# A change to a kernel

A Trainium2 kernel in Tile. Each change is traced through the code before it is run; then its result is given, and at the end why.

## The inputs

From the reference program:

~~~python
D_MODEL = 2048
BATCH = 1
SEQ = 256
DEPTH = 1
CHUNK = 64
Q_BLOCK = 128
EPS = 1e-6
MLA_HEADS = 8
MLA_Q_RANK = 512
MLA_KV_RANK = 512
MLA_NOPE = 128
MLA_ROPE = 64
MLA_V = 128
ROPE_THETA = 10000.0
MLA_WIDTH = MLA_HEADS * MLA_V
GLA_HEADS = 4
GLA_DK = 128
GLA_DV = 256
GLA_GATE_RANK = 16
GLA_GATE_NORMALIZER = 16.0
GLA_KEY = GLA_HEADS * GLA_DK
GLA_VAL = GLA_HEADS * GLA_DV
D_FF = 5632
N_MOD = 9
IN_SPLITS = (MLA_Q_RANK, MLA_KV_RANK, MLA_ROPE,
             GLA_KEY, GLA_KEY, GLA_VAL,
             GLA_GATE_RANK, GLA_VAL,
             D_MODEL, D_MODEL)
D_IN = sum(IN_SPLITS)
kernel_name = 'hybrid_mla_gla_macaron_adaln'
~~~

The reference program's inputs, by name, type and shape:

~~~text
x: float32 [1, 256, 2048]
c: float32 [1, 2048]
positions: int32 [1, 256]
w_ada: float32 [1, 2048, 18432]
b_ada: float32 [1, 18432]
g_ffn1: float32 [1, 2048]
w1_a: float32 [1, 2048, 5632]
w3_a: float32 [1, 2048, 5632]
w2_a: float32 [1, 5632, 2048]
g_mix: float32 [1, 2048]
w_in: float32 [1, 2048, 8272]
g_q_lat: float32 [1, 512]
w_uq: float32 [1, 512, 1536]
g_qn: float32 [1, 128]
g_qr: float32 [1, 64]
g_kv_lat: float32 [1, 512]
w_ukv: float32 [1, 512, 2048]
g_kn: float32 [1, 128]
g_kr: float32 [1, 64]
w_gk_up: float32 [1, 16, 512]
b_gk: float32 [1, 512]
g_gla: float32 [1, 256]
w_proj_a: float32 [1, 1024, 2048]
w_proj_b: float32 [1, 1024, 2048]
w_out: float32 [1, 2048, 2048]
g_ffn2: float32 [1, 2048]
w1_b: float32 [1, 2048, 5632]
w3_b: float32 [1, 2048, 5632]
w2_b: float32 [1, 5632, 2048]
g_final: float32 [1, 2048]
~~~

## The kernel

This version passes the check below. Parts that the changes do not touch are left out, as marked.

~~~python
import math
from contextlib import ExitStack, nullcontext
import numpy as np
import concourse.bass as bass
import concourse.tile as tile
from concourse import mybir
from concourse._compat import with_exitstack
F32 = mybir.dt.float32
F32R = mybir.dt.float32r
I32 = mybir.dt.int32
AF = mybir.ActivationFunctionType
ALU = mybir.AluOpType
AX = mybir.AxisListType
PSUM = bass.MemoryType.PSUM
P = 128
D = 2048
S = 256
TB = 2
KT = D // P
DFF = 5632
NC_FF = DFF // 512
H = 8
EPS = 1e-6
NEG = -3.0e38
MAGIC = 1.5 * 2.0 ** 23
INV2PI = [float.fromhex(v) for v in
# ... lines 27 to 32 stand in the diff
    PE, ACT, DVE, POOL, SP = nc.tensor, nc.scalar, nc.vector, nc.gpsimd, nc.sync
    const = ctx.enter_context(tc.tile_pool(name="const", bufs=1))
    wk = ctx.enter_context(tc.tile_pool(name="wk", bufs=2, reuse_waits="tile"))
    raws = ctx.enter_context(tc.tile_pool(name="raws", bufs=3, reuse_waits="tile"))
    hl = ctx.enter_context(tc.tile_pool(name="hl", bufs=6, reuse_waits="tile"))
    hTp = ctx.enter_context(tc.tile_pool(name="hTp", bufs=1, reuse_waits="tile"))
    psA = ctx.enter_context(tc.tile_pool(name="psA", bufs=2, space=PSUM, reuse_waits="tile"))
    psB = ctx.enter_context(tc.tile_pool(name="psB", bufs=4, space=PSUM, reuse_waits="tile"))
    def bank(name):
        return psB.tile([P, 512], F32, tag="bank", name=name)
    def acc_tile(name):
        return psA.tile([P, TB, 512], F32, tag="acc", name=name)
    def wkA(name):
        return wk.tile([P, 1024], F32, tag="wA", name=name)
# ... lines 47 to 55 stand in the diff
    rows = const.tile([P, 160], F32, name="rows")
    posi = const.tile([P, TB], I32, name="posi")
    ab = [const.tile([P, 2 * KT], F32, name=f"ab{i}") for i in range(3)]
    def rstd_of(dst, ss, n, width):
        t = wk.tile([P, 16], F32, tag="st", name="var", bufs=4)
        DVE.tensor_scalar(t[:, :width], ss, scalar1=1.0 / n, scalar2=EPS, op0=ALU.mult, op1=ALU.add)
        POOL.tensor_tensor(dst, t[:, :width], mhalf[:, :width], op=ALU.pow)
    def load_unit(ap, width=2048, pool=None):
        raw = pool() if pool else raws.tile([P, 2048], F32, tag="raw", name="raw")
        SP.dma_start(raw[:, :width], ap)
        return raw
    last_cast = [None]
    def split_raw(raw, src_cols, n):
        res = []
        per = max(1, (src_cols // n) // 2)
        k = 0
        while k * n < src_cols:
            w = min(per * n, src_cols - k * n)
            wh = hl.tile([P, 1024], F32R, tag="wh", name="wh")
            wl = hl.tile([P, 1024], F32R, tag="wl", name="wl")
            src = raw[:, k * n:k * n + w]
            last_cast[0] = ACT.copy(wh[:, :w], src)
            DVE.tensor_tensor(wl[:, :w], src, wh[:, :w].bitcast(F32), op=ALU.subtract)
            for q in range(w // n):
                res.append((wh[:, q * n:(q + 1) * n], wl[:, q * n:(q + 1) * n]))
            k += w // n
        return res
    def unit_parts(ap, nkt, n):
        return split_raw(load_unit(ap, nkt * n), nkt * n, n)
    def mm3(out, xh, xl, wh, wl, start, stop):
        PE.matmul(out, xh, wh, start=start, stop=False)
        PE.matmul(out, xh, wl, start=False, stop=False)
        PE.matmul(out, xl, wh, start=False, stop=stop)
    rate = [0.0, 0.0]
    def gemm(acc, units, n=512, tbm=None, mid=None, hook=None):
        total = sum(u[1] for u in units)
        tbm = tbm or (0, 0)
        i = 0
        held = []
        def run(tb, parts, i, xs, k0):
            for j, (wh, wl) in enumerate(parts):
                xh, xl = xs(k0 + j, tb)
                out = acc[tb][:, :n] if isinstance(acc, list) else acc[:, tb, :n]
                mm3(out, xh, xl, wh, wl, start=(i + j == 0), stop=(i + j == total - 1))
        for ui, (ap, nkt, k0, xs) in enumerate(units):
            if hook and ui in hook:
                hook[ui]()
            parts = unit_parts(ap, nkt, n)
            if tbm[0] <= ui < tbm[1]:
                held.append((parts, i, xs, k0))
                run(0, *held[-1])
                if ui == tbm[1] - 1:
                    if mid:
                        mid()
                    for h in held:
                        run(1, *h)
            else:
                for j, part in enumerate(parts):
                    if hook and j > 0 and ui + j / nkt in hook:
                        hook[ui + j / nkt]()
                    for tb in range(TB):
                        run(tb, [part], i + j, xs, k0 + j)
            i += nkt
            rate[1] += rate[0]
            while rate[1] >= 1.0:
                fill(1)
                rate[1] -= 1.0
        if hook and len(units) in hook:
            hook[len(units)]()
    ada_q = []
    ada_done = set()
    def ada_unit(c_bc, j, kt, pool=None):
        ada_done.add((j, kt))
        raw = load_unit(a["w_ada"][j, kt], pool=pool)
        dst = mod[:, j * 16 + kt:j * 16 + kt + 1]
        DVE.scalar_tensor_tensor(out=raw, in0=raw, scalar=1.0, in1=c_bc, op0=ALU.mult,
                                 op1=ALU.mult, accum_out=dst)
    def fill(k):
        while k > 0 and ada_q:
            ada_q.pop(0)()
            k -= 1
    def need(j, kt):
        while (j, kt) not in ada_done:
            fill(1)
# ... lines 140 to 166 stand in the diff
        need(3 * i, hi - 1)
        need(3 * i + 1, hi - 1)
        t = wk.tile([P, 16], F32, tag="st", name="modt", bufs=4)
        w = hi - lo
        DVE.tensor_tensor(ab[i][:, KT + lo:KT + hi], mod[:, sh + lo:sh + hi],
                          cols[:, C_BADA + sh + lo:C_BADA + sh + hi], op=ALU.add)
        DVE.tensor_tensor(t[:, :w], mod[:, sc + lo:sc + hi],
                          cols[:, C_BADA + sc + lo:C_BADA + sc + hi], op=ALU.add)
        DVE.scalar_tensor_tensor(out=ab[i][:, lo:hi], in0=t[:, :w], scalar=1.0,
                                 in1=cols[:, c_g + lo:c_g + hi], op0=ALU.add, op1=ALU.mult)
    def gate_rows(pool, i, scale, name):
        j = 3 * i + 2
        g = pool.tile([P, D], F32, tag="ring", name=name)
        have = set()
        def cols_of(kg):
            if kg not in have:
                have.add(kg)
                need(j, kg * 4 + 3)
                col = wk.tile([P, 16], F32, tag="st", name="gcol", bufs=4)
                k0 = j * 16 + kg * 4
                DVE.tensor_tensor(col[:, 0:4], mod[:, k0:k0 + 4],
                                  cols[:, C_BADA + k0:C_BADA + k0 + 4], op=ALU.add)
                if scale != 1.0:
                    DVE.tensor_scalar(col[:, 0:4], col[:, 0:4], scalar1=scale, scalar2=None, op0=ALU.mult)
                ps = bank("gate_ps")
                PE.transpose(ps[:4, :P], col[:, 0:4], ident)
                row = wk.tile([4, P], F32, tag="grow", name="gate_row", bufs=1)
                ACT.copy(row, ps[:4, :P])
                dst = a["scratch"][i, kg * 512:(kg + 1) * 512]
                POOL.dma_start(dst.rearrange("(k n) -> k n", k=4), row)
                POOL.dma_start(g[:, kg * 512:(kg + 1) * 512],
                               dst.rearrange("(o n) -> o n", o=1).to_broadcast([P, 512]))
            return g[:, kg * 512:(kg + 1) * 512]
        return cols_of
    ss_t = const.tile([P, TB, 4], F32, name="ss_t")
    rs_t = const.tile([P, TB], F32, name="rs_t")
    def sumsq_chunk(tb, n, eng=ACT):
        j = wkA("junk")
        xv, acc = x_sb[:, tb, n * 512:(n + 1) * 512], ss_t[:, tb, n:n + 1]
        if eng is ACT:
            ACT.activation(j[:, :512], xv, AF.Square, accum_out=acc)
        else:
            DVE.scalar_tensor_tensor(out=j[:, :512], in0=xv, scalar=1.0, in1=xv, op0=ALU.mult,
                                     op1=ALU.mult, accum_out=acc)
    def finish_rstd(tb):
        t = wk.tile([P, 16], F32, tag="st", name="ssum", bufs=4)
        DVE.tensor_reduce(t[:, 0:1], ss_t[:, tb, 0:3], axis=AX.X, op=ALU.add)
        DVE.tensor_scalar(t[:, 1:2], t[:, 0:1], scalar1=1.0 / D, scalar2=EPS, op0=ALU.mult, op1=ALU.add)
        DVE.tensor_scalar(t[:, 2:3], ss_t[:, tb, 3:4], scalar1=1.0 / D, scalar2=t[:, 1:2],
                          op0=ALU.mult, op1=ALU.add)
        POOL.tensor_tensor(rs_t[:, tb:tb + 1], t[:, 2:3], mhalf[:, 0:1], op=ALU.pow)
    def new_hT_tb(tb):
        return (hTp.tile([P, KT, P], F32R, tag=f"hTh{tb}", name="hTh"),
                hTp.tile([P, KT, P], F32R, tag=f"hTl{tb}", name="hTl"))
    def next_hT(i):
        hT = []
        def then(tb):
            hT.append(new_hT_tb(tb))
            for kg in range(4):
                with tc.high_priority() if kg == 0 else nullcontext():
                    norm_T(hT, i, tb, kg * 4, 4)
        return hT, then
    def new_hT():
        return [new_hT_tb(tb) for tb in range(TB)]
    def xs_of(hT):
# ... lines 232 to 244 stand in the diff
        hf = wkB("hf")
        for k in range(nk):
            kt = k0 + k
            o, s_ = hf[:, k * P:(k + 1) * P], ps[:, k * P:(k + 1) * P]
            if k % 2 == 0 and not early:
                DVE.tensor_scalar(o, s_, scalar1=ab[i][:, kt:kt + 1],
                                  scalar2=ab[i][:, KT + kt:KT + kt + 1], op0=ALU.mult, op1=ALU.add)
            else:
                ACT.activation(o, s_, AF.Identity, scale=ab[i][:, kt:kt + 1],
                               bias=ab[i][:, KT + kt:KT + kt + 1])
        hi = hT[tb][0][:, k0:k0 + nk, :]
        lo = hT[tb][1][:, k0:k0 + nk, :]
        hv = hf[:, :w].rearrange("p (k t) -> p k t", k=nk)
        ACT.copy(hi, hv)
        DVE.tensor_tensor(lo, hv, hi.bitcast(F32), op=ALU.subtract)
    def ffn_act(acc1, acc3):
        s = wkA("silu")
        sv = s.rearrange("p (t n) -> p t n", t=TB)
        ACT.activation(sv, acc1, AF.Silu)
        g = wkB("gact")
        DVE.tensor_tensor(g.rearrange("p (t n) -> p t n", t=TB), acc3, sv, op=ALU.mult)
        return g
    def ffn_gT(g, ring, name):
        gT = ring.tile([P, 2, 4, S], F32R, tag="ring", name=name)
        for kk in range(2):
            ps = bank("gT_ps")
            for k in range(2):
                for tb in range(TB):
                    c0 = tb * 512 + (kk * 2 + k) * P
                    PE.transpose(ps[:, k * S + tb * P:k * S + (tb + 1) * P], g[:, c0:c0 + P], ident)
            pv = ps.rearrange("p (k t) -> p k t", k=2)
            hi = gT[:, 0, kk * 2:kk * 2 + 2, :]
            ACT.copy(hi, pv)
            DVE.tensor_tensor(gT[:, 1, kk * 2:kk * 2 + 2, :], pv, hi.bitcast(F32), op=ALU.subtract)
        return gT
    def resid(acc, g, n, tbs, tail=False, then=None):
        with tc.high_priority() if tail and n == 3 else nullcontext():
            resid_ops(acc, g, n, tbs, tail)
# ... lines 283 to 285 left out
    def resid_ops(acc, g, n, tbs, tail):
        nt = len(tbs)
        t = wkA("res")
        tv = t[:, :nt * 512].rearrange("p (t n) -> p t n", t=nt)
        av = acc[tbs[0]].unsqueeze(1) if nt == 1 else acc
        DVE.tensor_tensor(tv, av, g(n).unsqueeze(1).broadcast_to([P, nt, 512]), op=ALU.mult)
        xv = x_sb[:, tbs[0]:tbs[0] + nt, n * 512:(n + 1) * 512]
        DVE.tensor_tensor(xv, xv, tv, op=ALU.add)
        for tb in tbs if tail else ():
            sumsq_chunk(tb, n)
            if n == 3:
                finish_rstd(tb)
    def add_product(units, g, n, tail, then, tbm, hook=None):
        g(n)
        if tail and n == 3:
            y = [bank("y0"), bank("y1")]
            gemm(y, units, tbm=tbm, mid=lambda: resid(y, g, n, [0], True, then))
            resid(y, g, n, [1], True, then)
        else:
            y = acc_tile("y")
            gemm(y, units, hook=hook)
            resid(y, g, n, [0, 1], tail)
    def ffn_down(w2, chunks, gTs, flush, g, tail, after=None, then=None):
        def xs_g(i):
            return lambda k, tb: (gTs[i][:, 0, k, tb * P:(tb + 1) * P],
                                  gTs[i][:, 1, k, tb * P:(tb + 1) * P])
        for n in range(4):
            add_product([(w2[c, n], 4, 0, xs_g(i)) for i, c in enumerate(chunks)], g, n, tail, then,
                        (len(chunks) - 3, len(chunks)), hook={2: flush} if n == 0 else None)
            if after:
                after(n)
    def up_units(w, c, xs):
        return [(w[kg, c], 4, kg * 4, xs) for kg in range(4)]
    def ffn_up(w1, w3, chunks, ring, xs, first=False):
        gTs, late = [], []
        def flush():
            while late:
                gTs.append(ffn_gT(late.pop(0), ring, "gT"))
        for c in chunks:
            a1 = acc_tile("a1")
            gemm(a1, up_units(w1, c, xs), tbm=(0, 3) if first and c == chunks[0] else None)
            flush()
            a3 = acc_tile("a3")
# ... lines 329 to 527 stand in the diff
            ACT.dma_start(rows[:, 0:128], a["rows"][:, 0:128].to_broadcast([P, 128]))
            ACT.dma_start(rows[:, 128:160], a["freq"].to_broadcast([P, 32]))
        rate[0] = RATE
        g_row = gate_rows(f1r, 0, 0.5, "ga1")
        ffn_down(a["w2_a"], list(range(NPRO)), gTs, lambda: gTs.append(ffn_gT(g_of.pop(NPRO - 1), f1r, "gT")), g_row, False)
        chunks = range(NPRO, NC_FF)
        gTs, flush = ffn_up(a["w1_a"], a["w3_a"], chunks, f1r, xs)
        mod_cols(1, 0, 16, C_GMX)
        hT, then = next_hT(1)
        ffn_down(a["w2_a"], list(chunks), gTs, flush, g_row, True, after=lambda n: fill(1000 if n == 2 else 0),
                 then=then)
        rate[0] = 0.0
    xs = xs_of(hT)
    def parts_T(dst_hi, dst_lo, src):
        ACT.copy(dst_hi, src)
        DVE.tensor_tensor(dst_lo, src, dst_hi.bitcast(F32), op=ALU.subtract)
    def v3(t, n=512):
        return t.rearrange("p (t n) -> p t n", t=TB)[:, :, :n]
    win = a["w_in"]
    def in_units(i):
        return [(win[kg, i], 4, kg * 4, xs) for kg in range(4)]
    I_KV, I_GA, I_GO, I_H, I_GB = 0, 1, 5, 7, 11
    with tc.tile_pool(name="mx", bufs=1, reuse_waits="tile") as mx:
# ... lines 551 to 553 left out
        with tc.tile_pool(name="mla", bufs=1, reuse_waits="tile") as ml:
            posf = ml.tile([P, TB], F32, name="posf")
            DVE.tensor_copy(posf, posi)
            scr = wkA("scr")
            part = lambda i: scr[:, i * 64:(i + 1) * 64]
            ang = part(0)
# ... lines 560 to 564 left out
            a2 = part(1)
            DVE.tensor_tensor(a2, ang, a1r.bitcast(F32), op=ALU.subtract)
            turn, tx, tr = part(2), part(3), part(4)
            def frac(dst, src):
                DVE.tensor_scalar(tr, src, scalar1=MAGIC, scalar2=None, op0=ALU.add)
                DVE.tensor_scalar(tr, tr, scalar1=-MAGIC, scalar2=None, op0=ALU.add)
                DVE.tensor_tensor(dst, src, tr, op=ALU.subtract)
# ... lines 572 to 574 left out
            for i, (src, j) in enumerate(terms):
# ... lines 576 to 580 left out
                else:
                    DVE.tensor_tensor(turn, turn, tx, op=ALU.add)
            frac(turn, turn)
            tbv = lambda t: t.rearrange("p (t f) -> p t f", t=TB)
            sn, cs, nsn = tbv(part(5)), tbv(part(6)), tbv(part(7))
            def sin_of(dst):
# ... lines 587 to 589 left out
                ACT.activation(dst.rearrange("p t f -> p (t f)"), tx, AF.Sin)
            sin_of(sn)
            DVE.tensor_scalar(turn, turn, scalar1=0.25, scalar2=None, op0=ALU.add)
# ... lines 593 to 595 left out
            scale = 192.0 ** -0.5
            gq = part(8)
            DVE.tensor_scalar(gq, rows[:, 0:64], scalar1=scale, scalar2=None, op0=ALU.mult)
            tabs = []
            for g in (gq, rows[:, 64:128]):
# ... lines 601 to 608 left out
                tabs.append((ta, tb_))
            gqk = ml.tile([P, 1], F32, name="gqk")
            DVE.scalar_tensor_tensor(out=gqk, in0=cols[:, C_GQN:C_GQN + 1], scalar=scale,
                                     in1=cols[:, C_GKN:C_GKN + 1], op0=ALU.mult, op1=ALU.mult)
            def latent(parts, c_g, name):
                junk = wkA("junk")
                ss = wk.tile([P, 16], F32, tag="st", name="lss", bufs=4)
                rs = ml.tile([P, TB], F32, tag="lrs", name="lrs", bufs=2)
# ... lines 617 to 629 left out
                def finish():
                    for kk in range(2):
# ... lines 632 to 638 left out
                        for k in range(2):
                            kt = kk * 2 + k
# ... lines 641 to 646 left out
            acc = acc_tile("lat")
# ... lines 648 to 650 left out
            for u in range(8):
                if u == 2:
                    kv_done()
                for j, (wh, wl) in enumerate(unit_parts(a["w_qc"][u], 2, 592)):
                    k = u * 2 + j
                    for tb in range(TB):
                        xh, xl = xs(k, tb)
# ... lines 658 to 672 left out
            kss = wk.tile([P, 16], F32, tag="st", name="kss", bufs=4)
# ... lines 674 to 694 left out
            def gate_a(n, hook):
                acc = acc_tile("ga")
# ... lines 697 to 699 left out
            def mla_pair(hp, k_hook):
# ... lines 701 to 708 left out
                kss = wk.tile([P, 16], F32, tag="st", name="kss", bufs=4)
                DVE.tensor_reduce(kss[:, 0:4], sk[:, :512].rearrange("p (g d) -> p g d", g=4),
                                  axis=AX.X, op=ALU.add)
# ... lines 712 to 721 left out
                st = {}
                def queries(hook):
# ... lines 724 to 728 left out
                    qss = wk.tile([P, 16], F32, tag="st", name="qss", bufs=4)
                    for tb in range(TB):
                        DVE.tensor_reduce(qss[:, tb * 2:tb * 2 + 2],
                                          sqv[:, tb, 0:256].rearrange("p (h d) -> p h d", h=2),
                                          axis=AX.X, op=ALU.add)
                        DVE.tensor_reduce(qss[:, 4 + tb * 2:6 + tb * 2],
                                          sqv[:, tb, 256:384].rearrange("p (h d) -> p h d", h=2),
                                          axis=AX.X, op=ALU.add)
# ... lines 737 to 757 left out
                def keys_T():
                    st["k"] = ml.tile([P, 2, S], F32, tag="kT", name="kT")
                    ACT.copy(flat(st["k"]), tr("kT_ps", kn, P))
                def queries_T():
                    st["q"] = ml.tile([P, 2, S], F32, tag="qT", name="qT")
# ... lines 763 to 776 left out
                        mxs = wk.tile([P, 16], F32, tag="st", name="mxs", bufs=4)
# ... lines 778 to 808 left out
            for hp in range(1, 4):
                parts = mla_pair(hp, {0: probs_T, 1: outputs})
# ... lines 811 to 816 left out
        for n in range(4):
            acc = acc_tile("pa")
# ... lines 819 to 822 left out
        with tc.tile_pool(name="late", bufs=1, reuse_waits="tile") as lt, ExitStack() as ctx2:
            c_bc = load_c(lt)
# ... lines 825 to 828 left out
            with tc.tile_pool(name="gla", bufs=1, reuse_waits="tile") as gl:
# ... lines 830 to 864 left out
                def gla_head(h, hook):
# ... lines 866 to 891 left out
                    st = gl.tile([P, 3, 256], F32, tag="st3", name="st3")
# ... lines 893 to 928 left out
                        gss = wk.tile([P, 16], F32, tag="st", name="gss", bufs=4)
# ... lines 930 to 956 left out
                def gate_b(n, hook=None):
                    acc = acc_tile("gb")
# ... lines 959 to 962 left out
                def proj_b(n, sb):
                    acc = acc_tile("pb")
# ... lines 965 to 974 left out
            mT = new_hT()
            def merge_T(kg):
                for tb in range(TB):
                    ps = bank("mT_ps")
                    for k in range(4):
                        PE.transpose(ps[:, k * P:(k + 1) * P],
                                     m_sb[:, tb, (kg * 4 + k) * P:(kg * 4 + k + 1) * P], ident)
                    parts_T(mT[tb][0][:, kg * 4:kg * 4 + 4, :], mT[tb][1][:, kg * 4:kg * 4 + 4, :],
# ... lines 983 to 988 left out
            lt2 = ctx2.enter_context(tc.tile_pool(name="late2", bufs=1, reuse_waits="tile"))
            g_row = gate_rows(lt2, 1, 1.0, "ga2")
            hT, then = next_hT(2)
            for n in range(4):
                if n == 3:
                    fill(1000)
                    mod_cols(2, 0, 16, C_GF2)
                add_product([(a["w_out"][kg, n], 4, kg * 4, xs_of(mT)) for kg in range(4)],
                            g_row, n, True, then, (1, 4), hook={1: lambda: merge_T(3)} if n == 0 else None)
            rate[0] = 0.0
    with tc.tile_pool(name="f2", bufs=1, reuse_waits="tile") as f2, \
            tc.tile_pool(name="f2r", bufs=7, reuse_waits="tile") as f2r:
        xs = xs_of(hT)
        c_bc = load_c(f2)
        q_ada(c_bc, 8)
        rate[0], rate[1] = 0.5, -4.0
        gTs, flush = ffn_up(a["w1_b"], a["w3_b"], range(6), f2r, xs, True)
        fill(1000)
        g_row = gate_rows(f2r, 2, 0.5, "ga3")
        ffn_down(a["w2_b"], list(range(6)), gTs, flush, g_row, False)
        chunks = range(6, NC_FF)
        gTs, flush = ffn_up(a["w1_b"], a["w3_b"], chunks, f2r, xs)
        gfin = f2.tile([P, D], F32, tag="cbc", name="gfin")
        ACT.dma_start(gfin, a["g_final"].to_broadcast([P, D]))
        def scale_g(n):
            if n < 3:
                for tb in range(TB):
                    xv = x_sb[:, tb, n * 512:(n + 1) * 512]
                    DVE.tensor_tensor(xv, xv, gfin[:, n * 512:(n + 1) * 512], op=ALU.mult)
        def finish(tb):
            r = rs_t[:, tb:tb + 1]
            part = lambda n: x_sb[:, tb, n * 512:(n + 1) * 512]
            DVE.scalar_tensor_tensor(out=part(3), in0=part(3), scalar=r, in1=gfin[:, 1536:2048],
                                     op0=ALU.mult, op1=ALU.mult)
            SP.dma_start(a["out"][tb, :, 1536:2048], part(3))
            ACT.mul(part(0), part(0), r)
            ACT.dma_start(a["out"][tb, :, 0:512], part(0))
            DVE.tensor_scalar(part(2), part(2), scalar1=r, scalar2=None, op0=ALU.mult)
            SP.dma_start(a["out"][tb, :, 1024:1536], part(2))
            ACT.mul(part(1), part(1), r)
            ACT.dma_start(a["out"][tb, :, 512:1024], part(1))
        ffn_down(a["w2_b"], list(chunks), gTs, flush, g_row, True, after=scale_g, then=finish)
def _units(w):
    K, N = w.shape
    return np.ascontiguousarray(
        w.reshape(K // 512, 4, 128, N // 512, 512).transpose(0, 3, 2, 1, 4)
    ).reshape(K // 512, N // 512, 128, 2048)
def _cols(v):
    return v.reshape(-1, 128).T
def _layout(i):
    f = {k: np.asarray(v) for k, v in i.items()}
    r = {"x": f["x"].reshape(TB, P, D), "c": f["c"].reshape(1, D)}
    r["pos"] = f["positions"].reshape(TB, P).T
    r["w_ada"] = f["w_ada"][0].T.reshape(9, KT, P, D)
    cols = np.concatenate([_cols(f[k][0]) for k in (
        "b_ada", "g_ffn1", "g_mix", "g_ffn2", "g_q_lat", "g_kv_lat", "g_qn", "g_kn")], axis=1)
    r["rows"] = np.concatenate([f[k][0] for k in ("g_qr", "g_kr", "g_gla")]).reshape(1, 384)
    r["g_final"] = f["g_final"].reshape(1, D)
    for k in ("w1_a", "w3_a", "w2_a", "w1_b", "w3_b", "w2_b", "w_proj_a", "w_proj_b", "w_out"):
        r[k] = _units(f[k][0])
    w = f["w_in"][0]
    q, kv, kr, gq, gk, gv, glr, go, ga, gb = np.split(
        w, np.cumsum([512, 512, 64, 512, 512, 1024, 16, 1024, 2048]), axis=1)
    heads = [p for h in range(4) for p in (gq[:, h * 128:(h + 1) * 128], gk[:, h * 128:(h + 1) * 128],
                                           gv[:, h * 256:(h + 1) * 256])]
    r["w_in"] = _units(np.concatenate([kv, ga, go] + heads + [gb], axis=1))
    qc = np.concatenate([q[:, :256], kr, q[:, 256:], glr], axis=1)
    r["w_qc"] = qc.reshape(8, 2, P, 592).transpose(0, 2, 1, 3).reshape(8, P, 1184)
    u = f["w_uq"][0].reshape(4, P, 4, 2, 192)
    u = np.concatenate([u[..., :128].reshape(4, P, 4, 256), u[..., 128:].reshape(4, P, 4, 128)], axis=-1)
    r["w_uq"] = u.transpose(2, 1, 0, 3).reshape(4, P, 4 * 384)
    r["w_ukv"] = f["w_ukv"][0].reshape(4, P, 4, 512).transpose(2, 1, 0, 3).reshape(4, P, 2048)
    r["w_gk"] = np.concatenate([f["w_gk_up"][0], f["b_gk"].reshape(1, 512)], axis=0)
    t = np.arange(P)
    same = (t[:, None] // 64) == (t[None, :] // 64)
# ... lines 1064 to 1071 stand in the diff
    import concourse.bacc as bacc
    from concourse.bass_utils import run_bass_kernel_spmd
    arrays = _layout(inputs)
    nc = bacc.Bacc("TRN2", target_bir_lowering=False, num_devices=1)
    aps = {k: nc.dram_tensor(f"in_{k}", v.shape, mybir.dt.from_np(v.dtype), kind="ExternalInput").ap()
           for k, v in arrays.items()}
    aps["out"] = nc.dram_tensor("out", (TB, P, D), F32, kind="ExternalOutput").ap()
    aps["scratch"] = nc.dram_tensor("scratch", (3, D), F32).ap()
    with tile.TileContext(nc) as tc:
        layer_kernel(tc, aps)
    r = run_bass_kernel_spmd(nc, [{f"in_{k}": v for k, v in arrays.items()}], core_ids=[0])
    return r.results[0]["out"].reshape(1, S, D)
~~~

## The check

Each version is built for the chip and then run in the instruction-level simulator with its race detector on. The run must end, and the outputs must be finite and agree with the reference within bounds. A version can fail by a data race, a semaphore race, a deadlock, NaN or inf, wrong values, a read of memory that it has not written, or a refusal by the build. The simulator fills memory that was never written with NaN and refuses most reads of bytes that still belong to an earlier tile. Tile gives a tile its slot at its first write; tiles of one tag take their slots in the order in which the code first writes them, while other ready work may be reordered; a deadlock over slots is found when the kernel is built.

## Change 1, to the kernel above

~~~diff
--- before.py
+++ after.py
@@ -27,6 +27,21 @@
           ("0x1.46p-3", "-0x1.9f2p-16", "-0x1.1b2p-30", "0x1.106p-44", "-0x1.6bp-57")]
 C_BADA, C_GF1, C_GMX, C_GF2, C_GQL, C_GKV, C_GQN, C_GKN = 0, 144, 160, 176, 192, 196, 200, 201
 R_GQR, R_GKR, R_GGLA, R_FREQ = 0, 64, 128, 384
+NPRO = 6
+GROUPS = (1, 5, 10)
+STARTS = [sum(GROUPS[:g]) for g in range(len(GROUPS))]
+EVERY = [(c, wi) for c in range(NPRO) for wi in range(2)]
+FRONT = [[], EVERY[-4:], EVERY[:4]]
+def opening_order():
+    slots = []
+    for gi, (k0, nk) in enumerate(zip(STARTS, GROUPS)):
+        by_row = nk - 2 if gi == len(GROUPS) - 1 else nk
+        last = FRONT[gi + 1] if gi + 1 < len(GROUPS) else []
+        slots += [(gi, *e, k0 + k) for k in range(by_row) for e in FRONT[gi]]
+        slots += [(gi, *e, k0 + k) for e in FRONT[gi] for k in range(by_row, nk)]
+        slots += [(gi, *e, k0 + k) for e in EVERY if e not in FRONT[gi] + last for k in range(nk)]
+        slots += [(gi, *e, k0 + k) for e in last for k in range(nk)]
+    return [slots[q:q + 4] for q in range(0, len(slots), 4)]
 @with_exitstack
 def layer_kernel(ctx: ExitStack, tc: tile.TileContext, a: dict):
     nc = tc.nc
@@ -47,9 +62,9 @@
     def wkB(name):
         return wk.tile([P, 1024], F32, tag="wB", name=name)
     x_sb = const.tile([P, TB, D], F32, name="x_sb")
-    small = const.tile([P, 588], F32, name="small")
-    cols, ident, tri, strict, ind = (small[:, 0:202], small[:, 202:330], small[:, 330:458],
-                                     small[:, 458:586], small[:, 586:588])
+    small = const.tile([P, 604], F32, name="small")
+    cT, ident, cols, tri, strict, ind = (small[:, 0:16], small[:, 16:144], small[:, 144:346], small[:, 346:474],
+                                         small[:, 474:602], small[:, 602:604])
     mhalf = const.tile([P, 16], F32, name="mhalf")
     POOL.memset(mhalf, -0.5)
     mod = const.tile([P, 144], F32, name="mod")
@@ -140,27 +155,32 @@
     def q_ada(c_bc, j):
         for kt in range(KT):
             ada_q.append(lambda kt=kt: ada_unit(c_bc, j, kt))
-    WARM = 16
     warm = []
+    pacc = []
+    def keep_warm(n):
+        for _ in range(n):
+            tc.keep_in_program_order(PE.matmul(warm[0], warm[1], warm[1], start=True, stop=True))
     def load_c(pool, first=False):
         c_bc = pool.tile([P, D], F32, tag="cbc", name="c_bc")
         if not first:
             ACT.dma_start(c_bc, a["c"].to_broadcast([P, D]))
             ACT.activation(c_bc, c_bc, AF.Silu)
             return c_bc
-        SP.dma_start(c_bc[0:1, :], a["c"])
+        SP.dma_start(small[:, 0:144], a["small"][:, 0:144])
         ones = wkA("ones")[:, :P]
         POOL.memset(ones, 1.0)
+        warm.extend([pacc[0][:, 0, 0:P], ones])
         ACT.activation(mod[:, 0:16], mhalf, AF.Silu)
-        ACT.activation(c_bc[0:1, :], c_bc[0:1, :], AF.Silu)
+        sT = wk.tile([P, 16], F32, tag="st", name="silu_c", bufs=4)
+        ACT.activation(sT, cT, AF.Silu)
+        keep_warm(6)
         for kg in range(4):
             ps = bank("c_ps")
-            PE.matmul(ps, ones[0:1, :], c_bc[0:1, kg * 512:(kg + 1) * 512], start=True, stop=True)
+            for k in range(4):
+                tc.keep_in_program_order(
+                    PE.transpose(ps[:, k * P:(k + 1) * P], sT[:, kg * 4 + k:kg * 4 + k + 1].broadcast_to([P, P]), ident))
             ACT.copy(c_bc[:, kg * 512:(kg + 1) * 512], ps)
-        ps = bank("warm")
-        for _ in range(WARM):
-            PE.matmul(ps[:, 0:P], ones, ones, start=True, stop=True)
-        warm.extend([ps, ones])
+        keep_warm(12)
         return c_bc
     def mod_cols(i, lo, hi, c_g):
         sh, sc = 3 * i * 16, (3 * i + 1) * 16
@@ -232,13 +252,16 @@
         return lambda k, tb: (hT[tb][0][:, k, :], hT[tb][1][:, k, :])
     def norm_T(hT, i, tb, k0, nk):
         mod_T(hT, i, tb, k0, nk, xn_T(tb, k0, nk))
-    def xn_T(tb, k0, nk):
+    last_xn = [None]
+    def xn_T(tb, k0, nk, in_order=False):
         w = nk * P
         xn = wkA("xn")
-        ACT.mul(xn[:, :w], x_sb[:, tb, k0 * P:k0 * P + w], rs_t[:, tb:tb + 1])
+        last_xn[0] = ACT.mul(xn[:, :w], x_sb[:, tb, k0 * P:k0 * P + w], rs_t[:, tb:tb + 1])
         ps = bank("xT")
         for k in range(nk):
-            PE.transpose(ps[:, k * P:(k + 1) * P], xn[:, k * P:(k + 1) * P], ident)
+            t = PE.transpose(ps[:, k * P:(k + 1) * P], xn[:, k * P:(k + 1) * P], ident)
+            if in_order:
+                tc.keep_in_program_order(t)
         return ps
     def mod_T(hT, i, tb, k0, nk, ps, early=False):
         w = nk * P
@@ -329,199 +352,182 @@
             gemm(a3, up_units(w3, c, xs))
             late.append(ffn_act(a1, a3))
         return gTs, flush
-    NPRO = 6
-    GROUPS = (3, 6, 7)
-    FRONT = ((0, 0), (0, 1), (1, 0))
     ADA_END = 5
     RATE = 0.75
     with tc.tile_pool(name="f1", bufs=1, reuse_waits="tile") as f1, \
             tc.tile_pool(name="f1r", bufs=7, reuse_waits="tile") as f1r:
+        raws_of = opening_order()
+        last_group = len(GROUPS) - 1
+        late, gTs, todo, g_of, silu_of, sums = [], [], [], {}, {}, {}
+        n_raw = [0]
+        def ramp_raw():
+            n_raw[0] += 1
+            n = n_raw[0]
+            ring = (n % 5 in (2, 4) if n < 10 else n % 4 == 0) and not late and not gTs
+            return (f1r.tile([P, 2048], F32, tag="ring", name="raw") if ring else
+                    raws.tile([P, 2048], F32, tag="raw", name="raw"))
+        pacc.extend([acc_tile("pacc"), acc_tile("pacc")])
         c_bc = load_c(f1, True)
-        for tb in range(TB):
-            for hf in range(2):
-                SP.dma_start(x_sb[:, tb, hf * 1024:(hf + 1) * 1024],
-                             a["x"][tb, :, hf * 1024:(hf + 1) * 1024])
-        SP.dma_start(small, a["small"])
-        for tb in range(TB):
-            for n in range(4):
-                sumsq_chunk(tb, n, DVE)
-            finish_rstd(tb)
-        hT = new_hT()
-        xs = xs_of(hT)
-        sums = []
-        gTs = []
-        starts = [sum(GROUPS[:g]) for g in range(len(GROUPS))]
-        raws_of, first_use = [], {}
-        for gi, nk in enumerate(GROUPS):
-            cw = [(c, wi) for c in range(NPRO) for wi in range(2) if (c, wi) not in FRONT]
-            step = 1 if gi == 0 else 2
-            slots = [(gi, c, wi, k) for q in range(0, nk, step) for c, wi in FRONT
-                     for k in range(q, min(q + step, nk))]
-            slots += [(gi, c, wi, k) for c, wi in cw for k in range(nk)]
-            per = len(FRONT) if gi == 0 else 4
-            head = len(FRONT) * nk
-            groups = [slots[q:min(q + per, head)] for q in range(0, head, per)]
-            groups += [slots[q:q + 4] for q in range(head, len(slots), 4)]
-            for grp in groups:
-                for _, c, wi, k in grp:
-                    first_use.setdefault(starts[gi] + k, len(raws_of))
-                raws_of.append(grp)
-        before = [sum(len(g) for g in raws_of[:r]) for r in range(len(raws_of) + 1)]
         for kt in range(KT):
             for j in (1, 0):
-                ada_q.append(lambda kt=kt, j=j: ada_unit(
-                    c_bc, j, kt, lambda: ramp_raw(f1r if kt < GROUPS[0] else None)))
+                ada_q.append(lambda kt=kt, j=j: ada_unit(c_bc, j, kt, ramp_raw))
         n_ada = len(ada_q)
         for j in (2, 3, 4, 5):
             q_ada(c_bc, j)
         n_all = len(ada_q)
-        marks = [(before[first_use[k]], 2 * (k + 1)) for k in range(GROUPS[0])]
-        for gi in range(1, len(GROUPS)):
-            k = starts[gi] + GROUPS[gi] - 1
-            marks.append((before[first_use[k]], 2 * (k + 1)))
-        marks.append((before[-1], n_ada + ADA_END))
+        fill(1)
+        for tb in range(TB):
+            SP.dma_start(x_sb[:, tb, :], a["x"][tb])
+        fill(1)
+        SP.dma_start(small[:, 144:604], a["small"][:, 144:604])
+        hT = new_hT()
+        xs = xs_of(hT)
+        early = (2, 3, 5, 6, 7, 9, 10, 12)
+        marks = [(len(early) - 1, early[-1]), (26, n_ada), (len(raws_of), n_ada + ADA_END)]
         def target(r):
-            b = before[r]
-            for (b0, n0), (b1, n1) in zip(marks, marks[1:]):
-                if b <= b1:
-                    return n0 + (n1 - n0) * (b - b0) / max(1, b1 - b0)
-            return marks[-1][1]
-        xnT = {}
-        blocks = []
-        for k0, nk in zip(starts, GROUPS):
-            blocks += [(k0, nk)] if nk <= 4 else [(k0 + q, min(2, nk - q)) for q in range(0, nk, 2)]
-        edges = [k0 + nk for k0, nk in blocks]
-        cast = [None]
-        hfs = {}
-        def issue_xT(upto):
-            while blocks and blocks[0][0] <= upto:
-                k0, nk = blocks.pop(0)
-                with tc.issue_after(cast[0].ins) if cast[0] else nullcontext():
-                    ps = [xn_T(tb, k0, nk) for tb in range(TB)]
-                for k in range(nk):
-                    xnT[k0 + k] = [p[:, k * P:(k + 1) * P] for p in ps]
-        lows = []
-        hdone = [0]
+            if r < len(early):
+                return early[r]
+            for (r0, n0), (r1, n1) in zip(marks, marks[1:]):
+                if r <= r1:
+                    return n0 + (n1 - n0) * (r - r0) // (r1 - r0)
+        xnT, hfs, lows = {}, {}, []
+        h_rows = [(k, 1) for k in range(6)] + [(k, 2) for k in range(6, KT, 2)]
+        def x_block(tb, k0):
+            ps = xn_T(tb, k0, 4, True)
+            for k in range(4):
+                xnT[k0 + k, tb] = ps[:, k * P:(k + 1) * P]
+            return ps
+        def keep_x(tb, k0, ps):
+            ACT.copy(x_sb[:, tb, k0 * P:(k0 + 4) * P], ps)
+            for k in range(4):
+                xnT.pop((k0 + k, tb))
         def h_tiles():
-            while True:
-                k0 = hdone[0]
-                n = 1 if k0 < GROUPS[0] else next((b1 - k0 for b1 in edges if b1 > k0), 1)
-                if k0 >= KT or any((j, k) not in ada_done for j in range(2) for k in range(k0, k0 + n)):
+            while h_rows:
+                k0, n = h_rows[0]
+                if any((j, k) not in ada_done for j in range(2) for k in range(k0, k0 + n)):
                     return
-                hdone[0] += n
+                h_rows.pop(0)
                 mod_cols(0, k0, k0 + n, C_GF1)
-                issue_xT(k0)
                 hf = wkB("hf")[:, :TB * n * P].rearrange("p (t k n) -> p t k n", t=TB, k=n)
-                for tb in range(TB):
-                    for k in range(n):
-                        ACT.activation(hf[:, tb, k], xnT[k0 + k][tb], AF.Identity,
-                                       scale=ab[0][:, k0 + k:k0 + k + 1],
-                                       bias=ab[0][:, KT + k0 + k:KT + k0 + k + 1])
-                    ACT.copy(hT[tb][0][:, k0:k0 + n, :], hf[:, tb])
-                lows.append((k0, n, hf))
+                for k in range(n):
+                    scale, bias = ab[0][:, k0 + k:k0 + k + 1], ab[0][:, KT + k0 + k:KT + k0 + k + 1]
+                    if (k0 + k, 0) in xnT:
+                        for tb in range(TB):
+                            with tc.issue_after(last_xn[0].ins):
+                                ACT.activation(hf[:, tb, k], xnT[k0 + k, tb], AF.Identity, scale=scale, bias=bias)
+                    else:
+                        ACT.activation(hf[:, :, k], x_sb[:, :, (k0 + k) * P:(k0 + k + 1) * P], AF.Identity,
+                                       scale=scale, bias=bias)
                 hfs[k0] = hf
+                if k0 >= GROUPS[0]:
+                    high_tiles(k0, n, hf)
+        def high_tiles(k0, n, hf):
+            for tb in range(TB):
+                ACT.copy(hT[tb][0][:, k0:k0 + n, :], hf[:, tb])
+            lows.append((k0, n, hf))
         def low_tiles():
             while lows:
                 k0, n, hf = lows.pop(0)
                 for tb in range(TB):
                     DVE.tensor_tensor(hT[tb][1][:, k0:k0 + n, :], hf[:, tb],
                                       hT[tb][0][:, k0:k0 + n, :].bitcast(F32), op=ALU.subtract)
-        parts = {}
-        late = []
-        front = {}
-        n_raw = [0]
-        issue_xT(0)
-        for _ in range(WARM // 2):
-            tc.keep_in_program_order(PE.matmul(warm[0][:, 0:P], warm[1], warm[1], start=True, stop=True))
-        def ramp_raw(pool):
-            if pool is None:
-                n_raw[0] += 1
-                pool = f1r if n_raw[0] % 4 == 0 and not late and not gTs else raws
-            return (f1r.tile([P, 2048], F32, tag="ring", name="raw") if pool is f1r else
-                    raws.tile([P, 2048], F32, tag="raw", name="raw"))
-        def evacuate(r, gi, c, wi, acc):
-            if gi == 0 and wi == 0:
-                sums.append(f1r.tile([P, 2, TB, 512], F32, tag="ring", name=f"sum{c}"))
-            if gi == 0:
-                if isinstance(acc, list):
-                    for tb in range(TB):
-                        ACT.copy(sums[c][:, wi, tb], acc[tb])
+        def pieces(e):
+            acc = pacc[slot_of[e]]
+            if isinstance(acc, list):
+                return [(acc[tb].unsqueeze(1), slice(tb, tb + 1)) for tb in range(TB)]
+            return [(acc, slice(0, TB))]
+        def add_up(e):
+            c, wi = e
+            if c not in sums:
+                sums[c] = [f1r.tile([P, 2, TB, 512], F32, tag="ring", name=f"sum{c}"), set()]
+            dst, have = sums[c]
+            for p, ts in pieces(e):
+                if wi in have:
+                    DVE.tensor_tensor(dst[:, wi, ts], p, dst[:, wi, ts], op=ALU.add)
                 else:
-                    ACT.copy(sums[c][:, wi], acc)
+                    ACT.copy(dst[:, wi, ts], p)
+            have.add(wi)
+        def silu(c):
+            silu_of[c] = wkA("silu")
+            ACT.activation(silu_of[c], sums[c][0][:, 0].rearrange("p t n -> p (t n)"), AF.Silu)
+        def glu(c):
+            g_of[c] = wkB("gact")
+            DVE.tensor_tensor(g_of[c], sums[c][0][:, 1].rearrange("p t n -> p (t n)"), silu_of.pop(c), op=ALU.mult)
+        def finished(r, gi, e):
+            if gi < last_group and e in FRONT[gi + 1] and e in FRONT_OPEN:
                 return
-            if isinstance(acc, list):
-                for tb in range(TB):
-                    DVE.tensor_tensor(sums[c][:, wi, tb], acc[tb], sums[c][:, wi, tb], op=ALU.add)
-            else:
-                DVE.tensor_tensor(sums[c][:, wi], acc, sums[c][:, wi], op=ALU.add)
-            if gi == len(GROUPS) - 1:
-                todo.append((r + 1, lambda: silu(c) if wi == 0 else glu(c)))
-                if wi == 1:
+            add_up(e)
+            free_slots.append(slot_of.pop(e))
+            if gi == last_group:
+                c, wi = e
+                todo.append((r + 1, lambda: glu(c) if wi else silu(c)))
+                if wi:
                     late.append(c)
                     if c < NPRO - 1:
                         todo.append((r + 3, lambda: gTs.append(ffn_gT(g_of.pop(c), f1r, "gT"))))
-        todo = []
-        g_of = {}
-        def silu(c):
-            front["pre", c] = wkA("silu")
-            ACT.activation(front["pre", c], sums[c][:, 0].rearrange("p t n -> p (t n)"), AF.Silu)
-        def glu(c):
-            g_of[c] = wkB("gact")
-            DVE.tensor_tensor(g_of[c], sums[c][:, 1].rearrange("p t n -> p (t n)"), front.pop(("pre", c)),
-                              op=ALU.mult)
         def do_todo(upto):
             with tc.issue_after(last_cast[0].ins):
                 for t in [t for t in todo if t[0] <= upto]:
                     todo.remove(t)
                     t[1]()
-        def product(acc, gi, c, wi, k):
+        def product(r, gi, e, k, weights):
+            first = e not in slot_of
+            if first:
+                slot_of[e] = free_slots.pop(0)
+            acc = pacc[slot_of[e]]
+            last = k == STARTS[gi] + GROUPS[gi] - 1
+            stop = last and not (gi < last_group and e in FRONT[gi + 1] and e in FRONT_OPEN)
             for tb in range(TB):
-                xh, xl = xs(starts[gi] + k, tb)
                 out = acc[tb] if isinstance(acc, list) else acc[:, tb, :]
-                if gi == 0 and (c, wi) in FRONT:
-                    PE.matmul(out, hfs[k][:, tb, 0], parts[gi, c, wi, k], start=(k == 0), stop=(k == GROUPS[0] - 1))
-                    continue
-                mm3(out, xh, xl, *parts[gi, c, wi, k], start=(k == 0), stop=(k == GROUPS[gi] - 1))
+                if gi == 0:
+                    PE.matmul(out, hfs[k][:, tb, 0], weights, start=first, stop=stop)
+                else:
+                    mm3(out, *xs(k, tb), *weights, start=first, stop=stop)
+            if last:
+                finished(r, gi, e)
+        FRONT_OPEN = FRONT[1][1:] + FRONT[2]
+        for tb in range(TB):
+            for n in range(4):
+                sumsq_chunk(tb, n, DVE if n % 2 else ACT)
+            finish_rstd(tb)
+            x_ps = x_block(tb, 0)
+            keep_warm(9)
+            if tb == 0:
+                held = x_ps
+        x_blocks = [lambda: keep_x(0, 0, held), lambda: keep_x(1, 0, x_ps)]
+        x_blocks += [lambda tb=tb, k0=k0: keep_x(tb, k0, x_block(tb, k0)) for k0 in (4, 8, 12) for tb in range(TB)]
+        pacc.append([bank("pacc0"), bank("pacc1")])
+        slot_of, free_slots = {}, [0, 1, 2]
+        x_again = [lambda tb=tb: SP.dma_start(x_sb[:, tb, :], a["x"][tb]) for tb in range(TB)]
         for r, grp in enumerate(raws_of):
             fill(int(target(r)) - (n_all - len(ada_q)))
-            if r < GROUPS[0]:
+            if r == 0:
                 h_tiles()
-                low_tiles()
-            raw = ramp_raw(None if r >= GROUPS[0] else raws)
-            b0 = 0
-            while b0 < len(grp):
-                b1 = b0 + 1
-                while b1 < len(grp) and grp[b1][:3] == grp[b0][:3]:
-                    b1 += 1
-                gi, c, wi, k = grp[b0]
-                while b0 < b1:
-                    kt = starts[gi] + grp[b0][3]
-                    w = min(b1 - b0, 4 - kt % 4)
-                    SP.dma_start(raw[:, b0 * 512:(b0 + w) * 512],
-                                 a[("w1_a", "w3_a")[wi]][kt // 4, c][:, (kt % 4) * 512:(kt % 4 + w) * 512])
-                    b0 += w
-            if r < GROUPS[0]:
-                for q, sl in enumerate(grp):
-                    parts[sl] = raw[:, q * 512:(q + 1) * 512]
+            raw = ramp_raw()
+            SP.dma_start(raw, a["w_open"][r])
+            if grp[0][0] == 0:
+                weights = [raw[:, q * 512:(q + 1) * 512] for q in range(4)]
             else:
-                for sl, part in zip(grp, split_raw(raw, len(grp) * 512, 512)):
-                    parts[sl] = part
-                cast[0] = last_cast[0]
+                if grp[0][0] == 1 and len(pacc) < 4:
+                    pacc.append([bank("pacc2"), bank("pacc3")])
+                    free_slots.insert(0, 3)
+                weights = split_raw(raw, 2048, 512)
                 do_todo(r)
+            if r == 3:
+                high_tiles(0, 1, hfs[0])
             low_tiles()
             h_tiles()
-            if any(k0 <= starts[gi] + k for k0, n, _ in lows for gi, c, wi, k in grp):
+            assert not h_rows or all(k < h_rows[0][0] for _, _, _, k in grp), (r, grp, h_rows)
+            if any(k0 <= k < k0 + n for k0, n, _ in lows for _, _, _, k in grp):
                 low_tiles()
-            if r + 1 < len(raws_of) and r >= GROUPS[0]:
-                issue_xT(int(target(r + 1)) // 2)
-            for gi, c, wi, k in grp:
-                if k == 0:
-                    front[c, wi] = (acc_tile("pacc") if (c, wi) != FRONT[-1] else
-                                    [bank("pacc0"), bank("pacc1")])
-                acc = front[c, wi]
-                product(acc, gi, c, wi, k)
-                if k == GROUPS[gi] - 1:
-                    evacuate(r, gi, c, wi, front.pop((c, wi)))
+            for q, ((gi, c, wi, k), w) in enumerate(zip(grp, weights)):
+                product(r, gi, (c, wi), k, w)
+                if gi == 0 and x_blocks and q < 3:
+                    x_blocks.pop(0)()
+            if not h_rows and x_again:
+                x_again.pop(0)()
+            if grp[-1][0] == last_group and (c, wi) not in FRONT[-1] and 3 in free_slots:
+                free_slots.remove(3)
         do_todo(len(raws_of) + 3)
         with tc.issue_after(last_cast[0].ins):
             ACT.dma_start(posi, a["pos"])
@@ -1064,8 +1070,11 @@
     tri = same & (t[:, None] <= t[None, :])
     strict = same & (t[:, None] > t[None, :])
     ind = (t[:, None] // 64) == np.arange(2)[None, :]
-    consts = np.concatenate([np.eye(P), tri, strict, ind], axis=1).astype(np.float32)
-    r["small"] = np.concatenate([cols, consts], axis=1)
+    consts = np.concatenate([tri, strict, ind], axis=1).astype(np.float32)
+    r["small"] = np.concatenate([f["c"].reshape(KT, P).T, np.eye(P, dtype=np.float32), cols, consts], axis=1)
+    r["w_open"] = np.stack([
+        np.concatenate([f[("w1_a", "w3_a")[wi]][0][k * P:(k + 1) * P, c * 512:(c + 1) * 512]
+                        for _, c, wi, k in slots], axis=1) for slots in opening_order()])
     r["freq"] = (10000.0 ** (-np.arange(0, 64, 2, dtype=np.float64) / 64)).astype(np.float32).reshape(1, 32)
     return {k: np.ascontiguousarray(v) for k, v in r.items()}
 def kernel(**inputs):
~~~

### Trace

1. Hunks in order.
- `opening_order()`: 192 slots `(gi,c,wi,k)` in 48 groups of 4.
- `small` grows to 604 columns: `cT` 0:16, `ident` 16:144, `cols` 144:346.
- `load_c`: loads `small[:, 0:144]`, adds `sT` (tag `st`), and builds `c_bc` by PE transposes of a broadcast column through tag `bank`. `keep_warm` writes `pacc[0][:, 0, 0:P]`.
- `xn_T`: records `last_xn`, optional program order.
- Opening loop: long-lived accumulators `pacc` (two `acc` tiles, four `bank` tiles). Transposed x is parked in `x_sb`, then reloaded. New `raw`/`ring` choice.
- Host: new `small` order and `w_open` [48,128,2048].

2. Schedule. `STARTS`=[0,1,6].
- r=0..2: k=0 for all 12 entries, `FRONT[1]` last.
- r=3..7: k=1..5 by row for (4,0),(4,1),(5,0),(5,1).
- r=8..12: chunks 2 and 3. r=13..17: `FRONT[2]`.
- r=18..25: k=6..13 by row for `FRONT[2]`. r=26,27: k=14,15.
- r=28..47: the other eight entries, ten rows each.

Every entry meets k=0..15 once, and `w_open` uses the same function.

3. `c_bc`. `cT[p,k]=c[k*128+p]`. Transposing column k broadcast to [P,P] gives `ps[i, k*128+p]=silu(c[...])` on every partition i, the wanted broadcast. `cT` and `ident` come from the first DMA in `load_c`. The operand is fp32 in SBUF, with partitions from dim 0 and a later step of 0, and the output is fp32 PSUM. Whether a zero step is accepted on a PE operand, the Trainium skill does not say; this stays open as a risk. `cols` arrives by `small[:, 144:604]`, traced before the first `mod_cols` at r=0.

4. Does the `assert` hold? Row k needs 2(k+1) ada units. `target` gives 2,3,5,6,7,9,10,12 for r=0..7, so rows 0,1,2,3,4,5 appear at r=0,2,3,5,6,7, and they are needed at r=0,3,4,5,6,7. Afterwards `12+20*(r-7)//19` reaches 16 at r=11, 20 at 15, 24 at 19, 28 at 23 and 32 at 26. The pairs starting at 6, 8, 10, 12, 14 are needed at r=18,20,22,24,26. The tightest case, r=26, is met because `fill` and `h_tiles()` precede the assert.

5. Low and high parts. At r=5,6,7,26 the row is made in the trip that uses it, and the `any(k0 <= k < k0 + n ...)` test calls `low_tiles()`. Row 0 of `hT` is written by `high_tiles(0, 1, hfs[0])` and `low_tiles()` at r=3, before `ffn_up` reads it. Tag `wB` has 2 slots: hf0 lives until r=3, hf1 from r=2 until r=3, and hf2 follows both releases without a cycle.

6. Parking in `x_sb`. Could `h_tiles` read untransposed columns? `x_blocks` has 8 entries, three popped per trip in r=0..2, so all are done by r=2. Row 0 reads the PSUM tiles through `xnT`. Row 1, at r=2, finds `(1,0)` popped and reads columns 128:256, written by `keep_x` at r=0 for both tb. Each `keep_x` overwrites only the 512 columns its own `xn_T` has read, and the sums of squares were taken earlier. `x_again` fires at r=26 and 27, once `h_rows` is empty and after the last read, so `resid` sees the original x.

7. Accumulator slots, `free_slots=[0,1,2]`.
- r=0 uses 0,1,2,0 and r=1 uses 1,2,0,1.
- r=2: (4,0) takes 2 and, not being in `FRONT_OPEN`, is added up. (4,1),(5,0),(5,1) hold 0,1,2 with `stop=False`.
- r=3: slot 3 is inserted; (4,0) takes it with `start=True`, and the others continue with `start=False`.
- r=7: (4,0) adds; (4,1),(5,0),(5,1) copy, since `wi` is not in `have`. Free list [3,0,1,2].
- r=8..12 use 3,0,1,2. `FRONT[2]` takes 3,0,1,2 and stays open until r=26,27.

No pop meets an empty list. The Trainium skill, "PSUM — Partial Sum Buffer", says a first matmul clears the written-bits of its whole bank on the quadrants it writes, so two groups open at once in one bank and quadrant break if both begin with such a first matmul. Here each (slot, tb) is a full 512-column bank. `keep_warm` touches slot 0 only before its first product, which has `start=True` and covers all 512 columns. The DVE add in `add_up` has one PSUM input.

8. Tag `bank`, 4 slots, early. The two held `xT` tiles plus `pacc0` and `pacc1` make 4. `keep_x(0,0)` and `keep_x(1,0)` follow q=0 and q=1 and free two; `pacc0` and `pacc1` are first written at q=2, and block (0,4) comes after. `pacc2` and `pacc3` are first written at r=3, after the last `xT` tile is copied out. The count never passes 4.

9. Tag `bank`, late. Can `gT_ps` deadlock? (0,1) finishes at r=26, which queues `ffn_gT` for r=29. At the end of r=27, `(c, wi)`=(1,1) is in `FRONT[-1]`, so slot 3 stays free and (2,0) takes it at r=28. At r=29 all four banks belong to `pacc[2]` and `pacc[3]`, so `gT_ps` must queue for a slot. (2,0) ends at r=30, its `add_up` is the last access to slot 3, and `free_slots.remove(3)` runs at the end of r=30. Does that `add_up` depend on `gT`? It needs raws 29 and 30 (tag `raw`, since `late` is non-empty), `wh`/`wl` tiles, `hT`, and the existing `sums[2]`. None waits on `gT_ps`, `gT` or `gact`. The `issue_after` edge points from the todo work to the cast, not back, and neither these products nor the `ffn_gT` transposes carry `keep_in_program_order`. Since ready work may be reordered, the products run first and two banks come free: a delay, with no cycle.

10. Other tags. `wB`: g0 (r=27) and g1 (r=28) fill both slots; g2 comes at r=33, after the banks of step 9 are released. `wA`: `ones` lives until the last `keep_warm(9)`, and `junk` and `xn` rotate through the other slot, each released by its own accessors. `issue_after(last_xn)` puts row 0's activations behind tb=1's `xn`, which needs nothing from them. `ring`, 7 slots: six sums by r=7 leave one slot for raws, each freed by its cast and subtract or by its ada product. From r=26 each `gT` follows the release of a sum by `glu`. At the end five `gT`, sum5 and `ga1` make 7, and the sixth `gT` takes sum5's slot.

11. Removed blocks carried no hand-written waits; the dependencies come from tile accesses. SBUF grows by 64 bytes per partition, and PSUM stays at 4+4 banks.

12. Weighing. No fault is certain on the printed lines. Two risks remain open. The first is a build refusal of the zero-step transpose operand, or of a group that opens in fp32 and continues in float32r. The second is the bank wait of step 9, should the scheduler not pass over the blocked transposes. The riskiest new access is `gT_ps` at r=29, closed by `free_slots.remove(3)` at r=30. The reuse of `x_sb` is closed by `if not h_rows and x_again`. The version is expected to pass.

Verdict before the run: it passes the check (chance of passing: 72 in 100).

### Result

The version passed the check.

## Why change 1 passed

A near version read memory that it had not written, or went out of bounds:

~~~text
RuntimeError: Attempt to read data for sbuf tensor hTh_154 (id: 22) accessed memory that's uninitialized
~~~

From that version to this one:

~~~diff
--- before.py
+++ after.py
@@ -420,9 +420,10 @@
                                        scale=scale, bias=bias)
                 hfs[k0] = hf
-                if k0 < GROUPS[0]:
-                    continue
-                for tb in range(TB):
-                    ACT.copy(hT[tb][0][:, k0:k0 + n, :], hf[:, tb])
-                lows.append((k0, n, hf))
+                if k0 >= GROUPS[0]:
+                    high_tiles(k0, n, hf)
+        def high_tiles(k0, n, hf):
+            for tb in range(TB):
+                ACT.copy(hT[tb][0][:, k0:k0 + n, :], hf[:, tb])
+            lows.append((k0, n, hf))
         def low_tiles():
             while lows:
@@ -513,4 +514,6 @@
                 weights = split_raw(raw, 2048, 512)
                 do_todo(r)
+            if r == 3:
+                high_tiles(0, 1, hfs[0])
             low_tiles()
             h_tiles()
~~~

The weakest place is row 0 of `hT`. With `GROUPS = (1, 5, 10)`, group 0 is k=0 alone, and its products read `hfs[k][:, tb, 0]` in fp32, not `hT`. Groups 1 and 2 read `xs(k, tb)` for k=1..15 only, so nothing in the opening loop needs row 0. The later `ffn_up(a["w1_a"], a["w3_a"], chunks, f1r, xs)` for chunks 6..10 does: `up_units` starts at `kg * 4` = 0, and `mm3` takes `hT[tb][0][:, 0, :]` and `hT[tb][1][:, 0, :]`.

`h_tiles` skips the copy for `k0 < GROUPS[0]`. The near version had `continue` there and no other write, so row 0 of `hTh` and `hTl` stayed unwritten, and the run stopped on an uninitialized read of `hTh_154`. The message names the tensor, not the reader; the likely reader is the first matmul of that `ffn_up`.

The lines `if r == 3: high_tiles(0, 1, hfs[0])` close it: they copy the high part for both tb and append to `lows`, and the `low_tiles()` directly below writes the low part. The rule comes from the code and the message: every row that `xs` can return needs a write before its first read. The pass is a simulator result; the chip was not run.

The trace in hindsight. Step 5 decided it: it traced row 0 of `hT` to `high_tiles(0, 1, hfs[0])` and `low_tiles()` at r=3, of which the near version lacked the first. Step 9 rested on the scheduler running the r=29 and r=30 products ahead of the blocked `gT_ps` transposes; the build found no deadlock, which settles it. Step 3 left the zero-step transpose operand open, and step 12 the group that opens in fp32 and continues in float32r; the build accepted both and the simulator's values agreed. On the chip both are not run.

To carry over. When a fast path reads a value from its staging tile and skips the write into the long-lived tile, list every later reader of that tile, here `xs` in `ffn_up`, and find the line that writes the skipped rows before them.
